# A change to a kernel

A Trainium2 kernel in raw Bass. Each change is traced through the code before it is run; then its result is given, and at the end why.

## The inputs

From the reference program:

~~~python
D_MODEL = 1024
BATCH = 1
SEQ = 256
DEPTH = 2
GRID_W = 64
D_GROUP = 256
N_GROUPS = 4
D_MIX = N_GROUPS * D_GROUP
HEAD_DIM = 64
CONV_A_WIDTH = 31
CONV_B_WIDTH = 3
SWA_Q_HEADS = D_GROUP // HEAD_DIM
SWA_KV_HEADS = 2
SWA_WINDOW = 128
SWA_BLOCK = 128
NA_HEADS = D_GROUP // HEAD_DIM
NA_KH_MAX = 8
NA_KW = 16
ROPE_THETA = 10000.0
EPS = 1e-6
NEG_INF = -1e30
SPLIT_SIZES = (
    D_GROUP, D_GROUP, D_GROUP,
    D_GROUP, D_GROUP, D_GROUP, D_GROUP,
    SWA_Q_HEADS * HEAD_DIM, SWA_KV_HEADS * HEAD_DIM,
    SWA_KV_HEADS * HEAD_DIM, D_GROUP,
    NA_HEADS * HEAD_DIM, NA_HEADS * HEAD_DIM,
    NA_HEADS * HEAD_DIM, D_GROUP,
)
D_IN = sum(SPLIT_SIZES)
D_MIX_2 = D_MODEL
FOX_WIDTH = D_MIX_2 // 4
DIL_WIDTH = D_MIX_2 // 4
HGRN_WIDTH = D_MIX_2 // 2
FOX_HEADS = FOX_WIDTH // HEAD_DIM
DIL_HEADS = DIL_WIDTH // HEAD_DIM
HGRN_EXPAND = 128
HGRN_HEADS = HGRN_WIDTH // HGRN_EXPAND
HGRN_VDIM = HGRN_WIDTH // HGRN_HEADS
HGRN_FDIM = HGRN_HEADS * HGRN_EXPAND
def setup_inputs(seed=0):
    out = dict(first_inputs(seed))
    for name, value in second_inputs(seed + 1).items():
        if name != "x":
            out[name + "_2"] = value
    return out
def setup_inputs(seed=0):
    import zlib
    import numpy as np
    out = dict(_drawn_inputs(seed))
    spreads = {}
    factors = {'conv_a_b': 4.641,
     'ln_a_g': 3.039,
     'ln_a_b': 8.0,
     'swa_sink': 8.0,
     'na_rpb': 5.955,
     'ffn1_norm_2': 4.644,
     'mix_norm_2': 4.104,
     'hgrn_lower_bounds_2': 31.968,
     'hgrn_out_norm_2': 22.678,
     'ffn2_norm_2': 5.581,
     'final_norm_2': 8.283}
    for name, (base, spread) in spreads.items():
        noise = np.random.default_rng([zlib.crc32(name.encode()), seed]).standard_normal(out[name].shape)
        drawn = base * np.exp(spread * noise) if base else spread * noise
        out[name] = jnp.asarray(drawn.astype(out[name].dtype))
    for name, factor in factors.items():
        out[name] = (out[name] * factor).astype(out[name].dtype)
    return out
~~~

## The kernel

This version passes the check below. Parts that the changes do not touch are left out, as marked.

~~~python
from contextlib import ExitStack
import numpy as np
import concourse.bass as bass
from concourse import mybir
F32 = mybir.dt.float32
F32R = mybir.dt.float32r
I32 = mybir.dt.int32
U8 = mybir.dt.uint8
ACT = mybir.ActivationFunctionType
ALU = mybir.AluOpType
X = mybir.AxisListType.X
P = 128
D = 1024
S = 256
KT = D // P
NT = S // P
DEPTH = 2
G = 256
HD = 64
NH = 4
# ... lines 21 to 23 left out
GRID_W = 64
GRID_ROWS = S // GRID_W
RPB_ROWS = 15
RPB_COLS = 31
NA_KW = 16
F = 2816
FT = F // P
RING = 3
# ... lines 32 to 40 left out
FF_COL = 3 * G
# ... lines 42 to 46 left out
NPROJ = 14
NWOUT = 4
LAYER_1 = NPROJ + NWOUT
FFN = FT + FT // 2
# ... lines 51 to 64 left out
C_ID, C_ROT1, C_SWAP, C_ROT2, C_COS, C_SIN, C_SWA, C_FOX, C_DIL, C_NA, C_FREQ, NCONST = (
    0, 128, 256, 384, 512, 768, 1024, 1536, 2048, 2560, 2624, 2626)
LEVELS = 7
# ... lines 68 to 95 left out
    for at, m in ((C_SWA, swa), (C_FOX, causal), (C_DIL, dil)):
# ... lines 97 to 109 left out
def stacks_kernel(nc, a, out):
    with ExitStack() as ctx:
# ... lines 112 to 115 left out
        def sem(name):
            return ctx.enter_context(nc.semaphore(name))
# ... lines 118 to 125 left out
        proj = sb("proj", [P, NPROJ, 2 * S])
# ... lines 127 to 130 left out
        tmp = sb("tmp", [P, 2 * S])
        y_f = sb("y_f", [P, 2 * S])
# ... lines 133 to 135 left out
        at_in = sb("at_in", [P, 2, NH, P])
        at_x = sb("at_x", [P, NH, P])
        cst = sb("cst", [P, NCONST])
        masks = sb("masks", [P, LEVELS + 1, P], U8)
        cos2 = sb("cos2", [P, S])
        sin2 = sb("sin2", [P, S])
# ... lines 142 to 147 left out
        sink_all = sb("sink_all", [P, DEPTH * NH])
        sink = sb("sink", [P, NH])
        foxb_all = sb("foxb_all", [NH, DEPTH])
        wff_all = sb("wff_all", [P, DEPTH, KT * NH])
# ... lines 152 to 158 left out
        minus_half = sb("minus_half", [P, 8])
# ... lines 160 to 163 left out
        bn_raw = sb("bn_raw", [P, NT, 6])
        bn = sb("bn", [P, NT, 2])
        ln_rstd = sb("ln_rstd", [P, NT])
# ... lines 167 to 171 left out
        conv_acc = wk[:, o1:o1 + 2 * S].rearrange("p (c w) -> p c w", c=2)
# ... lines 173 to 177 left out
        ident = cst[:, C_ID:C_ID + P]
# ... lines 179 to 189 stand in the diff
        aux = psum("aux", [P, 512])
        scratch = nc.dram_tensor("rpb_rows", (DEPTH * NH * RPB_ROWS, P), F32)
        shifted = nc.dram_tensor("rpb_shifted", (DEPTH * NH * RPB_ROWS, GRID_W, GRID_W), F32).ap()
        raw_in = [sem(f"raw_in{r}") for r in range(RING)]
# ... lines 194 to 198 left out
        rows_in, const_in = sem("rows_in"), sem("const_in")
        rpb_a, rpb_b = sem("rpb_a"), sem("rpb_b")
# ... lines 201 to 204 left out
        par_ready = sem("par_ready")
# ... lines 206 to 212 stand in the diff
        xn_ready = sem("xn_ready")
# ... lines 214 to 222 left out
        aux_written, aux_read = sem("aux_written"), sem("aux_read")
# ... lines 224 to 228 left out
        conv_ready = sem("conv_ready")
# ... lines 230 to 242 left out
        ho_ready, hms_ready, hon_ready = sem("ho_ready"), sem("hms_ready"), sem("hon_ready")
# ... lines 244 to 250 left out
        def rows_of(w, l):
            return w.rearrange("l (k p) c -> p l k c", p=P)[:, l]
        block = ctx.enter_context(nc.Block())
        @block.sync
        def _(sp):
# ... lines 256 to 261 left out
            def mixer(base, l, w_in, w_out, order, cols, wout):
                for i, name in enumerate(order):
                    src = rows_of(w_in, l)[:, :, cols[name]:cols[name] + G]
                    dst = w_raw[:, i % RING, :].rearrange("p (k c) -> p k c", k=KT)
                    load(base, 0, i, (dst[:, 0:4], src[:, 0:4]), (dst[:, 4:8], src[:, 4:8]))
                for j, g in enumerate(wout):
                    src = rows_of(w_out, l)
                    dst = w_raw[:, (NPROJ + j) % RING, :].rearrange("p (k c) -> p k c", k=2)
                    load(base, 0, NPROJ + j, (dst[:, 0], src[:, 2 * g]), (dst[:, 1], src[:, 2 * g + 1]))
            def ffn(base, l, wg, wu, wd):
                def gate_up(b, i, col):
                    dst = w_raw[:, i % RING, :].rearrange("p (k c) -> p k c", k=KT)
                    load(b, 0, i, (dst[:, :, 0:P], rows_of(wg, l)[:, :, bass.ds(col, P)]),
                         (dst[:, :, P:G], rows_of(wu, l)[:, :, bass.ds(col, P)]))
                def down(b, i, tile):
                    dst = w_raw[:, i % RING, :].rearrange("p (k c) -> p k c", k=2)
                    src = wd.rearrange("l (k p) c -> p l k c", p=P)[:, l]
# ... lines 279 to 289 left out
            with sp.Fori(0, DEPTH) as l:
                mixer(l * LAYER_1, l, a["w_in"], a["w_out"], ORDER_1, COLS_1, WOUT_1)
            with sp.Fori(0, DEPTH) as l:
                base = l * LAYER_2 + BASE_2
# ... lines 294 to 300 stand in the diff
                sp.wait_ge(out_ready, t + 1)
                sp.dma_start(out[0, t * P:(t + 1) * P, :], x[:, t, :]).then_inc(stored, 16)
            sp.wait_ge(stored, 16 * NT)
        @block.scalar
        def _(act):
            links = [0]
            def link(ins):
                links[0] += 1
                ins.then_inc(act_chain, 1)
                act.wait_ge(act_chain, links[0])
# ... lines 311 to 313 left out
            def round_hi(base, base3, i):
                r = i % RING
                act.wait_ge(raw_in[r], (base3 + i // RING) * 32 + 32)
                act.wait_ge(slot_done, base + i + 1)
                nc.scalar.activation(w_hi[:, r, :], w_raw[:, r, :], ACT.Copy).then_inc(hi_ready, 1)
            def norm(k, gk):
                for t in range(NT):
                    act.wait_ge(x_ready, k * 2 + t + 1)
                    nc.scalar.activation(xn[:, t, :], x[:, t, :], ACT.Square,
                                         accum_out=ss[:, t:t + 1]).then_inc(ss_ready, 1)
                if gk is None:
                    return
                for b in range(4):
                    act.wait_ge(xT_ready, gk * 4 + b + 1)
                    nc.scalar.activation(h_tile(h_hi, b), bank(b), ACT.Copy).then_inc(hhi_ready, 1)
# ... lines 329 to 331 left out
            def gate_tanh(p, g):
                act.wait_ge(gate_done, g + 1)
                nc.scalar.activation(tanh[:], proj[:, p, :], ACT.Tanh, scale=0.5).then_inc(tanh_ready, 1)
# ... lines 335 to 344 left out
            def pt_copy(un, u, mx):
                act.wait_ge(pt_written, un + u + 3)
                act.wait_ge(mix_written, mx + 1)
# ... lines 348 to 368 stand in the diff
            lb = parB_all[:, :, B_LB:B_LB + 4]
            nc.scalar.activation(hss.rearrange("p (l c) -> p l c", l=2), lb, ACT.Exp).then_inc(setup_act, 1)
            act.wait_ge(setup_dve, 2)
            nc.scalar.activation(parB_all[:, :, B_A:B_A + 4], parB_all[:, :, B_A:B_A + 4], ACT.Ln)
            nc.scalar.activation(parB_all[:, :, B_C1:B_C1 + 4], parB_all[:, :, B_C1:B_C1 + 4], ACT.Ln,
# ... lines 374 to 389 stand in the diff
                    round_hi(base, base3, i + RING)
                    if name == "a_v":
                        act.wait_ge(pj_read, l * NPROJ + i + 3)
                        gate_tanh(i, l * GATES_1 + gates)
                        gates += 1
                    if name in ("c_z", "d_z", "b_z", "a_z"):
                        act.wait_ge(pj_read, l * NPROJ + i + 3)
# ... lines 397 to 405 left out
                act.wait_ge(gate_done, l * GATES_1 + GATES_1 + 1)
# ... lines 407 to 420 stand in the diff
                    nc.scalar.activation(tmp_act[parity][:, 0:S], pj[:, parity, 0:S], ACT.Silu)
# ... lines 422 to 426 left out
                with act.Fori(0, FFN_TURNS) as j:
                    for i in range(2, 8):
                        s = (i - 2) // 3
                        if (i - 2) % 3 < 2:
# ... lines 431 to 437 stand in the diff
                pb2, fb = l * PROJ_2, l * (2 * FT)
                act.wait_ge(par_ready, l + DEPTH + 1)
# ... lines 440 to 445 stand in the diff
                    round_hi(mb, mb3, i + RING)
                    own_copy = pb2 + (2 * NPROJ + 2 * 1 + FT + i + 1)
# ... lines 448 to 471 left out
                    if 0 <= lv <= LEVELS:
# ... lines 473 to 475 left out
                        for side, src in ((1, fwd), (0, rev)):
                            ins = nc.scalar.activation(
                                ex.rearrange("p (n s h) -> p n s h", s=2, h=half_n)[:, :, side],
                                src.rearrange("p (n s h) -> p n s h", s=2, h=half_n)[:, :, side], ACT.Exp)
                        ins.then_inc(exp_ready, 1)
                    if SC_2 <= i < SC_2 + 4:
# ... lines 482 to 488 stand in the diff
                        load_gain(l * 3 + 5)
                ffn(l * 3 + 5, mb + LAYER_1, mb3 + LAYER_1 // RING, fb + FT)
            norm(DEPTH * 3 + 3, None)
        @block.vector
        def _(dve):
            links = [0]
            def link(ins):
                links[0] += 1
                ins.then_inc(dve_chain, 1)
                dve.wait_ge(dve_chain, links[0])
# ... lines 499 to 502 left out
            def split_lo(base, i):
                r = i % RING
                dve.wait_ge(hi_ready, base + i + 1)
                v.tensor_tensor(w_lo[:, r, :], w_raw[:, r, :], w_hi[:, r, :].bitcast(F32),
                                ALU.subtract).then_inc(lo_ready, 1)
# ... lines 508 to 519 left out
            def norm(k, gk):
                for _, ins in scaled(k, xn):
                    ins.then_inc(xn_ready, 1)
                for b in range(4):
                    dve.wait_ge(hhi_ready, gk * 4 + b + 1)
                    v.tensor_tensor(h_tile(h_lo, b), bank(b), h_tile(h_hi, b).bitcast(F32),
                                    ALU.subtract).then_inc(h_ready, 1)
# ... lines 527 to 563 left out
            def rotate(n, q, cos, sin, width, out):
# ... lines 565 to 567 left out
                dve.wait_ge(aux_written, n + 1)
                v.tensor_tensor(tmp[:, 0:w].rearrange(view, s=S), aux[:, 0:w].rearrange(view, s=S),
                                sin.unsqueeze(1).to_broadcast(shape), ALU.mult).then_inc(aux_read, 1)
                link(v.tensor_tensor(out.rearrange(view, s=S), q.rearrange(view, s=S),
                                     cos.unsqueeze(1).to_broadcast(shape), ALU.mult))
                dve.wait_ge(aux_read, n + 2)
                v.tensor_tensor(out, out, tmp[:, 0:w], ALU.add).then_inc(qk_ready, 1)
            dve.wait_ge(x_in, 16)
            dve.sem_inc(x_ready, 2)
            dve.sem_inc(lo_ready, 3)
            dve.sem_inc(sc_read, 1)
            dve.sem_inc(mix_read, 1)
            dve.sem_inc(aux_read, 1)
# ... lines 581 to 594 stand in the diff
            link(v.tensor_copy(parB_all[:, :, 0:B_ROWS],
                               aux[:, 2 * P:2 * P + DEPTH * B_ROWS].rearrange("p (l c) -> p l c", l=DEPTH)))
# ... lines 597 to 601 left out
            v.tensor_tensor(raw[1], raw[1], t0, ALU.subtract).then_inc(setup_dve, 1)
            dve.wait_ge(setup_act, 1)
# ... lines 604 to 612 left out
            for l in range(DEPTH):
                v.tensor_scalar(parB_all[:, l, B_A:B_A + 4], lb[l], LB_FLOOR, LN_SPLIT, ALU.max, ALU.max)
                v.tensor_scalar(parB_all[:, l, B_C1:B_C1 + 4], lb[l], LB_FLOOR, LN_SPLIT, ALU.max, ALU.min)
# ... lines 616 to 641 stand in the diff
                base, un, ax = l * LAYER_1, l * 4, [0]
                AX = lambda: l * AUX_1 + ax[0]
                def step_aux():
                    n = AX()
                    ax[0] += 1
                    return n
                v.tensor_copy(parA[:], parA_all[:, l, :])
                for s_, h in enumerate(HORDER):
                    v.tensor_copy(sink[:, s_:s_ + 1], sink_all[:, bass.ds(l * NH + h, 1)])
# ... lines 651 to 656 stand in the diff
                    for j in range(j0, j1):
                        for c in range(2):
                            w = parA[:, A_CW + 2 * j + c:A_CW + 2 * j + c + 1]
                            src = conv_in[:, c, j:j + S]
# ... lines 661 to 672 left out
                ix = {n: i for i, n in enumerate(ORDER_1)}
                two = "p (c s) -> p c s"
                def gated_y(u, kt):
# ... lines 676 to 679 left out
                    dve.wait_ge(aux_written, n + 1)
                    v.scalar_tensor_tensor(out=yv, in0=aux[:, 0:2 * P].rearrange("p (c s) -> p c s", s=P), scalar=0.5,
                                           in1=g[:, :, cols], op0=ALU.mult, op1=ALU.mult).then_inc(aux_read, 1)
                    dve.wait_ge(aux_read, n + 2)
                    split_y(yv, kt, cols, yc_ready if u < 2 else yd_ready, l * 2 + u % 2 + 1)
                lnx = proj[:, ix["a_v"], :].rearrange("p (t c) -> p t c", t=NT)
                for i, name in enumerate(ORDER_1):
                    if i == 7:
# ... lines 688 to 705 stand in the diff
                        gates += 1
                        if name == "a_v":
                            v.scalar_tensor_tensor(out=conv_in[:, :, PAD_A:PAD_A + S], in0=tanh[:].rearrange(two, s=S),
                                                   scalar=1.0, in1=proj[:, ix["a_u"], :].rearrange(two, s=S),
                                                   op0=ALU.add, op1=ALU.mult).then_inc(gate_done, 1)
                            dve.wait_ge(gate_done, l * GATES_1 + gates + 1)
                        else:
                            v.scalar_tensor_tensor(out=proj[:, i, :], in0=tanh[:], scalar=1.0, in1=proj[:, i, :],
# ... lines 714 to 719 stand in the diff
                        rotate(step_aux(), proj[:, ix["c_kv"], 0:S], cst[:, C_COS:C_COS + S],
                               cst[:, C_SIN:C_SIN + S], 1, kc[:, 0, :])
# ... lines 722 to 751 left out
                    if name == "b_z":
# ... lines 753 to 755 left out
                        split_y(y_f[:].rearrange(two, s=S), 2, slice(0, S), yb_ready, l + 1)
                    if 2 <= i < 12:
# ... lines 758 to 763 stand in the diff
                for c in range(2):
                    ins = v.tensor_scalar(conv_acc[:, c], aux[:, c * S:(c + 1) * S], parA[:, A_LG + c:A_LG + c + 1],
                                          parA[:, A_LB + c:A_LB + c + 1], ALU.mult, ALU.add)
                    ins.then_inc(aux_read if c else ln_half, 1)
                dve.wait_ge(aux_read, n + 2)
                dve.wait_ge(ln_half, l + 1)
                dve.sem_inc(ln_ready, 1)
                dve.wait_ge(ln_tanh, l + 1)
                ca = conv_acc.rearrange("p c w -> p (c w)")
                link(v.scalar_tensor_tensor(out=ca, in0=tanh[:], scalar=1.0, in1=ca, op0=ALU.add, op1=ALU.mult))
                link(v.scalar_tensor_tensor(out=y_f[:], in0=ca, scalar=0.25, in1=proj[:, ix["a_z"], :],
# ... lines 775 to 787 stand in the diff
                    link(v.tensor_tensor(yv, tmp_act[parity][:, 0:S], tmp_act[parity][:, S:2 * S], ALU.mult))
                    hi, lo = y_hi[:, g % 4, :], y_lo[:, g % 4, :]
                    link(v.tensor_copy(hi, yv))
                    v.tensor_tensor(lo, yv, hi.bitcast(F32), ALU.subtract).then_inc(prod_ready, 1)
# ... lines 792 to 794 left out
                with dve.Fori(0, FFN_TURNS) as j:
                    relink()
                    for i in range(2, 8):
                        s = (i - 2) // 3
                        if (i - 2) % 3 < 2:
                            g = 2 + 2 * s + (i - 2) % 3
# ... lines 801 to 807 stand in the diff
                base = l * LAYER_2 + BASE_2
# ... lines 809 to 812 left out
                v.tensor_tensor(wff_lo[:], wff_all[:, l, :], wff_hi[:].bitcast(F32), ALU.subtract).then_inc(par_ready, 1)
                pj2, fb = l * PROJ_2 + DEPTH * NPROJ, l * (2 * FT)
# ... lines 815 to 820 stand in the diff
                    n = l * AUX_2 + DEPTH * AUX_1 + ax2[0] - 1
                    dve.wait_ge(aux_written, n + 1)
                    dve.sem_inc(dve_step, 1)
                    return n
                def plain_y(u, kt):
                    next_aux()
                    cols = slice((u % 2) * P, (u % 2 + 1) * P)
                    src = aux[:, 0:2 * P].rearrange("p (c s) -> p c s", s=P)
                    split_y(src, kt, cols, yc_ready if u < 2 else yd_ready, l * 2 + 2 * DEPTH + u % 2 + 1)
                    dve.sem_inc(aux_read, 1)
# ... lines 831 to 845 left out
                for i, name in enumerate(ORDER_2):
# ... lines 847 to 907 left out
                    if 0 <= u < 4:
                        at = (C_FOX if u < 2 else C_DIL) + (u % 2) * S
# ... lines 910 to 919 left out
                for t in range(NT):
                    next_aux()
                    o = fwd[:, t * 512:(t + 1) * 512]
                    v.tensor_copy(o, aux[:]).then_inc(aux_read, 1)
                    dve.wait_ge(aux_read, l * AUX_2 + DEPTH * AUX_1 + ax2[0] + 1)
# ... lines 925 to 927 left out
                dve.sem_inc(ho_ready, 1)
                split_lo(mb, NPROJ + RING)
# ... lines 930 to 936 stand in the diff
                    dve.wait_ge(aux_read, l * AUX_2 + DEPTH * AUX_1 + ax2[0] + 1)
# ... lines 938 to 944 stand in the diff
            for _, ins in scaled(DEPTH * 3 + 3, x):
                ins.then_inc(out_ready, 1)
        @block.gpsimd
        def _(pool):
            g = nc.gpsimd
            links = [0]
            def link(ins):
                links[0] += 1
                ins.then_inc(pool_chain, 1)
                pool.wait_ge(pool_chain, links[0])
# ... lines 955 to 957 left out
            def inverse_root(out_, sums, scratch_, count, n, ready):
                link(g.tensor_scalar(scratch_, sums, 1.0 / count, EPS, ALU.mult, ALU.add))
                g.tensor_tensor(out_, scratch_, minus_half[:, 0:n], ALU.pow).then_inc(ready, 1)
            def norm(k):
                for t in range(NT):
                    c = slice(t, t + 1)
# ... lines 964 to 973 stand in the diff
            pool.wait_ge(rpb_b, 16)
# ... lines 975 to 984 stand in the diff
                            :, bass.ds(l * (NH * RPB_ROWS) + (h * RPB_ROWS + 7 - r), GRID_ROWS), :]
                        dst = na_bias[(r % 2) * GRID_W:(r % 2 + 1) * GRID_W, r // 2, s_, :]
                        pool.dma_start(dst.rearrange("p (a b) -> p a b", b=GRID_W), src).then_inc(bias_in, 16)
                pool.wait_ge(bias_in, l * 256 + 256)
                nb = na_bias.rearrange("p t h (a b) -> p (t h a) b", b=GRID_W)
                g.tensor_tensor(nb, nb, cst[:, C_NA:C_NA + GRID_W].unsqueeze(1).to_broadcast([P, 32, GRID_W]),
                                ALU.add).then_inc(bias_ready, 1)
# ... lines 992 to 998 stand in the diff
                norm(l * 3 + 4)
                for lv in range(LEVELS):
# ... lines 1001 to 1006 left out
                    g.tensor_tensor(f[:, :, 1], f[:, :, 1], f[:, :, 0, hn - 1:hn].to_broadcast(shape),
                                    ALU.add).then_inc(fr_ready, 1)
                pool.wait_ge(ho_ready, l + DEPTH + 1)
                pool.sem_inc(pool_step, 1)
# ... lines 1011 to 1014 left out
        def _(pe):
            t_ = nc.tensor
# ... lines 1017 to 1024 left out
            def project(base, i, q, bank, kind, between=None):
                hi, lo = slot(i, KT)
                pe.wait_ge(lo_ready, base + i + 4)
                pe.wait_ge(pj_read, q + 1)
                for half in range(2):
                    if half and between:
                        between()
                    fm = kind == "FM" or (kind == "KV" and half == 0)
                    if fm:
                        o = pj[:, bank, half * S:(half + 1) * S]
                        for kt in range(KT):
                            c = slice(half * P, (half + 1) * P)
                            ins = product(o, hi[:, kt, c], lo[:, kt, c], h_hi[:, kt, :], h_lo[:, kt, :],
                                          kt == 0, kt == KT - 1)
                        continue
                    for t in (range(NT) if kind == "KV" else [half]):
                        c = slice(P, G) if kind == "KV" else slice(0, G)
                        n = P if kind == "KV" else G
                        at = S + t * P if kind == "KV" else t * G
                        for kt in range(KT):
                            tt = slice(t * P, (t + 1) * P)
                            ins = product(pj[:, bank, at:at + n], h_hi[:, kt, tt], h_lo[:, kt, tt],
                                          hi[:, kt, c], lo[:, kt, c], kt == 0, kt == KT - 1)
                ins.then_inc(slot_done, 1)
            def tm_sum(base, i, first, last, kts, between=None):
                hi, lo = slot(i, 2)
                for b in range(4):
                    if b == 2 and between:
                        between()
                    t, half = b // 2, b % 2
                    for kk in range(2):
                        tt = slice(t * P, (t + 1) * P)
                        c = slice(half * 512, (half + 1) * 512)
                        ins = product(big[:, b, :], y_hi[:, kts + kk, tt], y_lo[:, kts + kk, tt],
                                      hi[:, kk, c], lo[:, kk, c], first and kk == 0, last and kk == 1)
                    if last and b < 3:
                        ins.then_inc(acc_done, 1)
                ins.then_inc(slot_done, 1)
                if last:
                    pe.wait_ge(slot_done, base + i + 4)
                    pe.sem_inc(acc_done, 1)
            def norm(k, gk):
                for b in range(4):
                    if b % 2 == 0:
                        pe.wait_ge(xn_ready, gk * 2 + b // 2 + 1)
                    for j in range(4):
                        kt = (b % 2) * 4 + j
                        ins = t_.transpose(big[:, b, j * P:(j + 1) * P], xn[:, b // 2, kt * P:(kt + 1) * P], ident)
                    ins.then_inc(xT_ready, 1)
                pe.wait_ge(h_ready, gk * 4 + 4)
# ... lines 1075 to 1109 left out
            with pe.Fori(0, DEPTH) as l:
                base, un = l * LAYER_1, l * 4
                n_aux = [0]
                ix = {n: i for i, n in enumerate(ORDER_1)}
                def aux_free():
                    pe.wait_ge(aux_read, l * AUX_1 + n_aux[0] + 1)
                    n_aux[0] += 1
                pe.wait_ge(par_ready, l + 1)
                norm(l, l)
                for i, name in enumerate(ORDER_1):
                    kind = {"c_kv": "KV", "d_v": "TM"}.get(name, "FM")
                    def second_key():
# ... lines 1122 to 1136 stand in the diff
                        pe.wait_ge(pj_read, l * NPROJ + ix[src] + 3)
                        for c in range(2 if i == 4 else 1):
                            ins = t_.matmul(aux[:, c * S:(c + 1) * S], rot1, proj[:, ix[src], c * S:(c + 1) * S],
                                            start=True, stop=True)
                        ins.then_inc(aux_written, 1)
                    u = i - SC_1
                    if 0 <= u < 4:
                        def half(b, h):
                            return b[(h % 2) * HD:(h % 2 + 1) * HD]
                        if u < 2:
                            pe.wait_ge(aux_read, l * AUX_1 + 4)
# ... lines 1148 to 1162 left out
                    if 0 <= u - 3 < 4:
                        aux_free()
                        pe.wait_ge(mix_read, l * 4 + u - 3 + 2)
# ... lines 1166 to 1184 stand in the diff
                project(base, 1, q + 1, 1, "FM")
# ... lines 1186 to 1207 left out
            with pe.Fori(0, DEPTH) as l:
# ... lines 1209 to 1212 left out
                mb, mq, n_aux2, ax0 = base + FFN, q2 + FT, [0], l * AUX_2 + DEPTH * AUX_1
# ... lines 1214 to 1216 left out
                def aux_free():
                    pe.wait_ge(aux_read, ax0 + n_aux2[0] + 1)
                    n_aux2[0] += 1
# ... lines 1220 to 1225 left out
                for i, name in enumerate(ORDER_2):
# ... lines 1227 to 1273 left out
                    if i in (7, 8):
                        aux_free()
                        src = ix["dq" if i == 7 else "dk"]
# ... lines 1277 to 1281 left out
                    if 0 <= u - 3 < 4:
# ... lines 1283 to 1286 left out
                        ins.then_inc(aux_written, 1)
                def hgrn_out(t):
                    aux_free()
                    for h in range(NH):
                        vh = [proj[:, ix["hi0"] + h // 2, tk * S + (h % 2) * P:tk * S + (h % 2 + 1) * P] for tk in range(2)]
                        o = aux[:, h * P:(h + 1) * P]
                        if t == 1:
                            t_.matmul(o, at_x[:, h, :], vh[0], start=True, stop=False, skip_group_check=True)
                        ins = t_.matmul(o, at_in[:, t, h, :], vh[t], start=t == 0, stop=True, skip_group_check=True)
                    ins.then_inc(aux_written, 1)
                def w_out(j, between=None):
                    grp = WOUT_2[j]
                    pe.wait_ge(lo_ready, mb + NPROJ + j + 4)
                    sem_, value = [(yc_ready, l * 2 + 2 * DEPTH + 2), (yd_ready, l * 2 + 2 * DEPTH + 2),
# ... lines 1301 to 1308 stand in the diff
                    aux_free()
# ... lines 1310 to 1313 left out
                    ins.then_inc(aux_written, 1)
# ... lines 1315 to 1320 left out
def kernel(**inputs):
# ... lines 1322 to 1324 left out
    consts, masks = constants()
# ... lines 1326 to 1344 left out
~~~

## The check

Each version is built for the chip and then run in the instruction-level simulator with its race detector on. The run must end, and the outputs must be finite and agree with the reference within bounds. A version can fail by a data race, a semaphore race, a deadlock, NaN or inf, wrong values, a read of memory that it has not written, or a refusal by the build. The simulator fills memory that was never written with NaN and refuses most reads of bytes that still belong to an earlier tile.

## Change 1, to the kernel above

~~~diff
--- before.py
+++ after.py
@@ -179,11 +179,13 @@
         rot1 = cst[:, C_ROT1:C_ROT1 + P]
         swap = cst[:, C_SWAP:C_SWAP + P]
         rot2 = cst[:, C_ROT2:C_ROT2 + P]
-        pos_i = proj[:, 0, 0:S].bitcast(I32)
-        angle, turns = proj[:, 1, 0:S], proj[:, 2, 0:S]
-        masks_in = proj[:, 4:6, :].rearrange("p a b -> p (a b)").rearrange("p (m t) -> p m t", t=P)
-        FIRST_CONSTS = 16 * 3
-        CONSTS = 16 * (5 + DEPTH)
+        padded = y_f[0:DEPTH * NH * RPB_ROWS, 0:P]
+        pos_i = y_f[:, S:2 * S].bitcast(I32)
+        part_of = y_f[:, 0:S].rearrange("p (a b) -> p a b", b=P)
+        angle, turns = at_x[:, 0:2, :], at_x[:, 2:4, :]
+        masks_in = at_in[:].rearrange("p a b c -> p (a b) c")
+        FIRST_CONSTS = 16 * 4
+        CONSTS = 16 * (4 + DEPTH)
         pj = psum("pj", [P, 2, 512])
         big = psum("big", [P, 4, 512])
         mix = psum("mix", [P, 512])
@@ -206,7 +208,8 @@
         dve_chain = sem("dve_chain")
         act_chain = sem("act_chain")
         pool_chain = sem("pool_chain")
-        setup_act, setup_dve, setup_pool = sem("setup_act"), sem("setup_dve"), sem("setup_pool")
+        setup_act, setup_dve = sem("setup_act"), sem("setup_dve")
+        angles_ready, sines_ready = sem("angles_ready"), sem("sines_ready")
         x_ready = sem("x_ready")
         ss_ready = sem("ss_ready")
         rstd_ready = sem("rstd_ready")
@@ -294,7 +297,7 @@
                 ffn(base, l, a["ffn1_w_gate_2"], a["ffn1_w_up_2"], a["ffn1_w_down_2"])
                 mixer(base + FFN, l, a["w_in_2"], a["w_out_2"], ORDER_2, COLS_2, WOUT_2)
                 ffn(base + FFN + LAYER_1, l, a["ffn2_w_gate_2"], a["ffn2_w_up_2"], a["ffn2_w_down_2"])
-            for r in range(RING):
+            for r in range(RING - 1):
                 sp.wait_ge(lo_ready, SLOTS + r + 1)
                 sp.sem_inc(raw_in[r], 32)
             for t in range(NT):
@@ -348,21 +351,23 @@
                 nc.scalar.activation(pT[:], big[:, 2:4, :].rearrange("p a b -> p (a b)"), ACT.Copy).then_inc(pt_read, 1)
             def load_gain(k):
                 act.dma_start(gain[:], a["gains"][k].partition_broadcast(P)).then_inc(gain_in, 16)
+            def load_rest():
+                act.dma_start(cst[:, C_COS:NCONST], a["consts"][:, C_COS:NCONST]).then_inc(const_in, 16)
+                act.dma_start(pos_i, a["positions_2"][0].partition_broadcast(P)).then_inc(const_in, 16)
+                for dst, src in (
+                        (masks_in, a["masks"]),
+                        (foxb_all[:], a["fox_forget_bias_2"].rearrange("l h -> h l"))):
+                    act.dma_start(dst, src, allow_slow_non_contiguous=True).then_inc(const_in, 16)
+                for l in range(DEPTH):
+                    act.dma_start(wff_all[:, l, :].rearrange("p (k c) -> p k c", k=KT),
+                                  rows_of(a["w_in_2"], l)[:, :, FF_COL:FF_COL + NH]).then_inc(const_in, 16)
             act.dma_start(x[:], a["x"][0].rearrange("(t p) d -> p t d", p=P)).then_inc(x_in, 16)
             act.dma_start(rows[0:A_ROWS, 0:DEPTH, :], a["rows_1"].rearrange("l r p -> r l p")).then_inc(rows_in, 16)
             act.dma_start(rows[0:DEPTH * B_ROWS, DEPTH, :], a["rows_2"]).then_inc(rows_in, 16)
             act.dma_start(cst[:, 0:C_COS], a["consts"][:, 0:C_COS]).then_inc(rows_in, 16)
+            act.dma_start(sink_all[:], a["swa_sink"].rearrange("l h -> (l h)").partition_broadcast(P)
+                          ).then_inc(rows_in, 16)
             load_gain(0)
-            act.dma_start(cst[:, C_COS:NCONST], a["consts"][:, C_COS:NCONST]).then_inc(const_in, 16)
-            act.dma_start(pos_i, a["positions_2"][0].partition_broadcast(P)).then_inc(const_in, 16)
-            for dst, src in (
-                    (masks_in, a["masks"]),
-                    (sink_all[:], a["swa_sink"].rearrange("l h -> (l h)").partition_broadcast(P)),
-                    (foxb_all[:], a["fox_forget_bias_2"].rearrange("l h -> h l"))):
-                act.dma_start(dst, src, allow_slow_non_contiguous=True).then_inc(const_in, 16)
-            for l in range(DEPTH):
-                act.dma_start(wff_all[:, l, :].rearrange("p (k c) -> p k c", k=KT),
-                              rows_of(a["w_in_2"], l)[:, :, FF_COL:FF_COL + NH]).then_inc(const_in, 16)
             act.sem_inc(pj_read, 2)
             act.sem_inc(pt_read, 1)
             act.wait_ge(setup_dve, 1)
@@ -374,16 +379,15 @@
                                  scale=1.0 / LN_SPLIT)
             nc.scalar.activation(parB_all[:, :, B_L1M:B_L1M + 4], parB_all[:, :, B_L1M:B_L1M + 4],
                                  ACT.Ln).then_inc(setup_act, 1)
-            for i in range(RING):
+            for i in range(RING - 1):
                 round_hi(0, 0, i)
-            act.wait_ge(setup_dve, 3)
-            nc.scalar.activation(sin2[:], sin2[:], ACT.Sin)
-            nc.scalar.activation(cos2[:], cos2[:], ACT.Sin).then_inc(setup_act, 1)
+            load_rest()
             with act.Fori(0, DEPTH) as l:
                 relink()
                 base, base3, un = l * LAYER_1, l * (LAYER_1 // RING), l * 4
                 act.wait_ge(par_ready, l + 1)
                 norm(l, l)
+                round_hi(base, base3, RING - 1)
                 gates = 0
                 for i, name in enumerate(ORDER_1):
                     copy_out(base, i, i)
@@ -407,14 +411,18 @@
                 act.wait_ge(ln_ready, l + 1)
                 nc.scalar.activation(tanh[:], conv_acc.rearrange("p c w -> p (c w)"), ACT.Tanh,
                                      scale=0.5).then_inc(ln_tanh, 1)
-                for j in range(1, NWOUT):
+                for j in range(1, NWOUT - 1):
                     round_hi(base, base3, NPROJ + j + RING)
+            act.wait_ge(angles_ready, 1)
+            nc.scalar.activation(sin2[:], sin2[:], ACT.Sin)
+            nc.scalar.activation(cos2[:], cos2[:], ACT.Sin).then_inc(sines_ready, 1)
             norm(DEPTH, None)
             act.wait_ge(x_ready, 2 * DEPTH + 4)
             load_gain(DEPTH + 1)
             def ffn(k, base, base3, pbase):
                 norm(k, k - 1)
                 load_gain(k + 1)
+                round_hi(base, base3, RING - 1)
                 def evacuate(b, pb, i, g, parity):
                     act.wait_ge(slot_done, b + i + 4)
                     act.wait_ge(prod_ready, pb + g + 1)
@@ -431,7 +439,6 @@
                             g = 2 + 2 * s + (i - 2) % 3
                             evacuate(base + 6 * j, pbase + 4 * j, i, g, g % 2)
                         round_hi(base + 6 * j, base3 + 2 * j, i + RING)
-                round_hi(base, base3, FFN - 1 + RING)
             with act.Fori(0, DEPTH) as l:
                 relink()
                 base, base3 = l * LAYER_2 + BASE_2, l * (LAYER_2 // RING) + BASE_2 // RING
@@ -440,6 +447,7 @@
                 ffn(l * 3 + 3, base, base3, fb)
                 norm(l * 3 + 4, l * 3 + 3)
                 mb, mb3, un = base + FFN, base3 + FFN // RING, l * 4 + 8
+                round_hi(mb, mb3, RING - 1)
                 gates = 0
                 for i, name in enumerate(ORDER_2):
                     copy_out(mb, i, i)
@@ -482,7 +490,7 @@
                         softmax_exp(un, i - SC_2, False)
                     if SC_2 + 1 <= i < SC_2 + 5:
                         pt_copy(un, i - SC_2 - 1, l * 4 + 8 + i - SC_2 - 1)
-                for jj in range(NWOUT):
+                for jj in range(NWOUT - 1):
                     round_hi(mb, mb3, NPROJ + jj + RING)
                     if jj == 0:
                         act.wait_ge(mix_written, l * 4 + 8 + 5)
@@ -581,14 +589,11 @@
             dve.sem_inc(gate_done, 1)
             dve.sem_inc(prod_ready, 2)
             dve.sem_inc(xq_ready, 1)
-            v.memset(minus_half[:], -0.5).then_inc(setup_pool, 1)
             for c in range(2):
                 v.memset(conv_in[:, c, 0:PAD_A], 0.0)
                 v.memset(conv_in[:, c, PAD_A + S:WA], 0.0)
                 v.memset(cb_in[:, c, 0:1], 0.0)
                 v.memset(cb_in[:, c, S + 1:S + 2], 0.0)
-            v.memset(at_in[:, 0], 0.0)
-            link(v.memset(at_in[:, 1], 0.0))
             dve.wait_ge(par_T, 1)
             for l in range(DEPTH):
                 v.tensor_copy(parA_all[:, l, :], aux[:, l * P:l * P + A_ROWS])
@@ -616,26 +621,11 @@
                 v.tensor_scalar(parB_all[:, l, B_KS:B_KS + 4], lb[l], -0.5, 0.5, ALU.mult, ALU.add)
                 ins = v.tensor_scalar(parB_all[:, l, B_L1M:B_L1M + 4], lb[l], -1.0, 1.0, ALU.mult, ALU.add)
             ins.then_inc(setup_dve, 1)
-            dve.wait_ge(const_in, CONSTS)
-            v.tensor_copy(masks[:], masks_in)
-            link(v.tensor_copy(angle, pos_i))
-            link(v.tensor_scalar(angle, angle, cst[:, C_FREQ:C_FREQ + 1], None, ALU.mult))
-            for dst, quarter in ((sin2, 0.0), (cos2, 0.25)):
-                link(v.tensor_scalar(turns, angle, 1.0 / (2 * np.pi), quarter, ALU.mult, ALU.add))
-                link(v.tensor_scalar(turns, turns, 12582912.0, None, ALU.add))
-                link(v.tensor_scalar(turns, turns, -12582912.0, None, ALU.add))
-                link(v.scalar_tensor_tensor(out=dst[:], in0=turns, scalar=-6.28125, in1=angle, op0=ALU.mult, op1=ALU.add))
-                for part in (-0.0019350051879882812, -3.0199159819e-07):
-                    link(v.scalar_tensor_tensor(out=dst[:], in0=turns, scalar=part, in1=dst[:], op0=ALU.mult, op1=ALU.add))
-                link(v.tensor_scalar(dst[:], dst[:], 2 * np.pi * quarter, None, ALU.add))
-                link(v.tensor_scalar(dst[:], dst[:], 3.1415925, -3.1415925, ALU.min, ALU.max))
-            dve.sem_inc(setup_dve, 1)
             dve.wait_ge(setup_act, 2)
             la, c1 = parB_all[:, :, B_A:B_A + 4], parB_all[:, :, B_C1:B_C1 + 4]
             link(v.tensor_tensor(la, la, c1, ALU.add))
             link(v.tensor_tensor(c1, parB_all[:, :, B_L1M:B_L1M + 4], la, ALU.subtract))
-            dve.wait_ge(rpb_b, 16)
-            for i in range(RING):
+            for i in range(RING - 1):
                 split_lo(0, i)
             with dve.Fori(0, DEPTH) as l:
                 relink()
@@ -651,6 +641,7 @@
                 link(v.memset(bn_raw[:], 0.0))
                 v.tensor_scalar(parA[:, A_CW:A_CB], parA[:, A_CW:A_CB], 0.5, None, ALU.mult).then_inc(par_ready, 1)
                 norm(l, l)
+                split_lo(base, RING - 1)
                 def own(i):
                     dve.wait_ge(pj_read, l * NPROJ + i + 3)
                 def taps(j0, j1):
@@ -688,18 +679,6 @@
                         n = step_aux()
                         dve.wait_ge(aux_written, n + 1)
                         v.tensor_copy(kc[:, 1, :], aux[:, 0:S]).then_inc(aux_read, 1)
-                    if i == 13:
-                        n = step_aux()
-                        dve.wait_ge(aux_written, n + 1)
-                        for t in range(NT):
-                            link(v.bn_stats(bn_raw[:, t, :], aux[:, t * S:(t + 1) * S]))
-                            link(v.bn_aggr(bn[:, t, :], bn_raw[:, t, :]))
-                        v.tensor_copy(ln_rstd[:], bn[:, :, 1]).then_inc(ho_ready, 1)
-                        dve.wait_ge(hms_ready, l + 1)
-                        for t in range(NT):
-                            ins = v.tensor_scalar(lnx[:, t, :], aux[:, t * S:(t + 1) * S], bn[:, t, 0:1],
-                                                  ln_rstd[:, t:t + 1], ALU.subtract, ALU.mult)
-                        ins.then_inc(aux_read, 1)
                     split_lo(base, i + RING)
                     if name in ("a_v", "c_z", "d_z", "b_z", "a_z"):
                         dve.wait_ge(tanh_ready, l * GATES_1 + gates + 1)
@@ -714,6 +693,7 @@
                                                    op0=ALU.add, op1=ALU.mult).then_inc(gate_done, 1)
                             dve.wait_ge(gate_done, l * GATES_1 + gates + 1)
                     if i == 4:
+                        dve.wait_ge(const_in, CONSTS)
                         rotate(step_aux(), proj[:, ix["c_q"], :], cst[:, C_COS:C_COS + S], cst[:, C_SIN:C_SIN + S],
                                2, proj[:, ix["c_q"], :])
                     if i == 5:
@@ -758,6 +738,17 @@
                         taps((i - 2) * TAPS_A // 10, (i - 1) * TAPS_A // 10)
                     if i == 11:
                         dve.sem_inc(conv_ready, 1)
+                n = step_aux()
+                dve.wait_ge(aux_written, n + 1)
+                for t in range(NT):
+                    link(v.bn_stats(bn_raw[:, t, :], aux[:, t * S:(t + 1) * S]))
+                    link(v.bn_aggr(bn[:, t, :], bn_raw[:, t, :]))
+                v.tensor_copy(ln_rstd[:], bn[:, :, 1]).then_inc(ho_ready, 1)
+                dve.wait_ge(hms_ready, l + 1)
+                for t in range(NT):
+                    ins = v.tensor_scalar(lnx[:, t, :], aux[:, t * S:(t + 1) * S], bn[:, t, 0:1],
+                                          ln_rstd[:, t:t + 1], ALU.subtract, ALU.mult)
+                ins.then_inc(aux_read, 1)
                 split_lo(base, NPROJ + RING)
                 n = step_aux()
                 dve.wait_ge(aux_written, n + 1)
@@ -775,13 +766,15 @@
                                             op0=ALU.mult, op1=ALU.mult))
                 split_y(y_f[:].rearrange(two, s=S), 0, slice(0, S), ya_ready, l + 1)
                 assert ax[0] == AUX_1
-                for j in range(1, NWOUT):
+                for j in range(1, NWOUT - 1):
                     split_lo(base, NPROJ + j + RING)
                 add_to_x(l, 1.0)
+            dve.wait_ge(sines_ready, 1)
             for _, ins in scaled(DEPTH, x):
                 ins.then_inc(x_ready, 1)
             def ffn(k, section, base, pjb, pb):
                 norm(k, k - 1)
+                split_lo(base, RING - 1)
                 def activation(pj_n, g, parity):
                     dve.wait_ge(pj_read, pj_n + 3)
                     yv = y_f[:, parity * S:(parity + 1) * S]
@@ -801,7 +794,6 @@
                             activation(pjb + 4 * j + g, g, g % 2)
                         split_lo(base + 6 * j, i + RING)
                 relink()
-                split_lo(base, FFN - 1 + RING)
                 add_to_x(section, 0.5)
             with dve.Fori(0, DEPTH) as l:
                 relink()
@@ -815,6 +807,7 @@
                 ffn(l * 3 + 3, l * 3 + DEPTH, base, pj2, fb)
                 norm(l * 3 + 4, l * 3 + 3)
                 mb, un, ax2 = base + FFN, l * 4 + 2 * 4, [0]
+                split_lo(mb, RING - 1)
                 ix = {n: i for i, n in enumerate(ORDER_2)}
                 def next_aux():
                     ax2[0] += 1
@@ -930,7 +923,6 @@
                 dve.wait_ge(hms_ready, l + DEPTH + 1)
                 v.tensor_tensor(fwd.rearrange("p (g e) -> p g e", e=P), fwd.rearrange("p (g e) -> p g e", e=P),
                                 hrs.unsqueeze(2).to_broadcast([P, 8, P]), ALU.mult).then_inc(hon_ready, 1)
-                split_lo(mb, NPROJ + 1 + RING)
                 for q in range(2):
                     next_aux()
                     v.tensor_tensor(y_f[:], aux[:], proj[:, ix["hg0"] + q, :], ALU.mult).then_inc(aux_read, 1)
@@ -938,7 +930,7 @@
                     split_y(y_f[:].rearrange("p (c s) -> p c s", s=S), 4 + 2 * q, slice(0, S),
                             yh_ready, l * 2 + q + 1)
                 assert ax2[0] == AUX_2, ax2
-                for j in (2, 3):
+                for j in (1, 2):
                     split_lo(mb, NPROJ + j + RING)
                 add_to_x(l * 3 + DEPTH + 1, 1.0)
                 ffn(l * 3 + 5, l * 3 + DEPTH + 2, mb + LAYER_1, pj2 + FT + NPROJ, fb + FT)
@@ -964,10 +956,27 @@
                     pool.wait_ge(ss_ready, k * 2 + t + 1)
                     pool.sem_inc(pool_step, 1)
                     inverse_root(rstd[:, c], ss[:, c], ms[:, c], D, 1, rstd_ready)
-            padded = tmp[0:DEPTH * NH * RPB_ROWS, 0:P]
-            g.memset(padded, 0.0).then_inc(setup_pool, 1)
-            pool.wait_ge(setup_pool, 2)
-            pool.dma_start(tmp[0:DEPTH * NH * RPB_ROWS, 48:48 + RPB_COLS],
+            link(g.memset(minus_half[:], -0.5))
+            norm(0)
+            pool.wait_ge(const_in, CONSTS)
+            g.tensor_copy(masks[:], masks_in)
+            sin_, cos_ = (b[:].rearrange("p (a b) -> p a b", b=P) for b in (sin2, cos2))
+            link(g.tensor_copy(angle, pos_i.rearrange("p (a b) -> p a b", b=P)))
+            g.memset(at_in[:], 0.0)
+            link(g.tensor_scalar(angle, angle, cst[:, C_FREQ:C_FREQ + 1], None, ALU.mult))
+            for dst, quarter in ((sin_, 0.0), (cos_, 0.25)):
+                link(g.tensor_scalar(turns, angle, 1.0 / (2 * np.pi), quarter, ALU.mult, ALU.add))
+                link(g.tensor_scalar(turns, turns, 12582912.0, None, ALU.add))
+                link(g.tensor_scalar(turns, turns, -12582912.0, None, ALU.add))
+                link(g.tensor_copy(dst, angle))
+                for part in (-6.28125, -0.0019350051879882812, -3.0199159819e-07):
+                    link(g.tensor_scalar(part_of, turns, part, None, ALU.mult))
+                    link(g.tensor_tensor(dst, dst, part_of, ALU.add))
+                link(g.tensor_scalar(dst, dst, 2 * np.pi * quarter, None, ALU.add))
+                link(g.tensor_scalar(dst, dst, 3.1415925, -3.1415925, ALU.min, ALU.max))
+            pool.sem_inc(angles_ready, 1)
+            link(g.memset(padded, 0.0))
+            pool.dma_start(padded[:, 48:48 + RPB_COLS],
                            a["na_rpb"].rearrange("l h r c -> (l h r) c")).then_inc(rpb_a, 16)
             pool.wait_ge(rpb_a, 16)
             pool.dma_start(scratch.ap(), padded).then_inc(rpb_b, 16)
@@ -975,10 +984,8 @@
             pool.dma_start(shifted, bass.AP(scratch, 63, [[P, DEPTH * NH * RPB_ROWS], [-1, GRID_W], [1, GRID_W]])
                            ).then_inc(rpb_a, 16)
             pool.wait_ge(rpb_a, 32)
-            pool.wait_ge(const_in, CONSTS)
             with pool.Fori(0, DEPTH) as l:
                 relink()
-                norm(l)
                 for s_, h in enumerate(HORDER):
                     for r in range(GRID_ROWS):
                         src = shifted.rearrange("n c k -> c n k")[
@@ -992,7 +999,7 @@
                 pool.wait_ge(ho_ready, l + 1)
                 pool.sem_inc(pool_step, 1)
                 inverse_root(ln_rstd[:], ln_rstd[:], ms, 1.0, NT, hms_ready)
-            norm(DEPTH)
+                norm(l + 1)
             with pool.Fori(0, DEPTH) as l:
                 relink()
                 norm(l * 3 + 3)
@@ -1122,15 +1129,7 @@
                         aux_free()
                         pe.wait_ge(qk_ready, l * 2 + 2)
                         t_.matmul(aux[:, 0:S], swap, kc[:, 0, :], start=True, stop=True).then_inc(aux_written, 1)
-                    def conv_to_tm():
-                        aux_free()
-                        pe.wait_ge(conv_ready, l + 1)
-                        for t in range(NT):
-                            for c in range(2):
-                                at = t * S + c * P
-                                ins = t_.transpose(aux[:, at:at + P], conv_acc[:, c, t * P:(t + 1) * P], ident)
-                        ins.then_inc(aux_written, 1)
-                    project(base, i, l * NPROJ + i, i % 2, kind, {7: second_key, 13: conv_to_tm}.get(i))
+                    project(base, i, l * NPROJ + i, i % 2, kind, second_key if i == 7 else None)
                     if i in (4, 5):
                         aux_free()
                         src = "c_q" if i == 4 else "c_kv"
@@ -1166,19 +1165,27 @@
                         for c in range(2):
                             ins = t_.transpose(aux[:, c * P:(c + 1) * P], o_tm[:, c * P:(c + 1) * P], ident)
                         ins.then_inc(aux_written, 1)
+                def conv_to_tm():
+                    aux_free()
+                    pe.wait_ge(conv_ready, l + 1)
+                    for t in range(NT):
+                        for c in range(2):
+                            at = t * S + c * P
+                            ins = t_.transpose(aux[:, at:at + P], conv_acc[:, c, t * P:(t + 1) * P], ident)
+                    ins.then_inc(aux_written, 1)
+                def ln_to_fm():
+                    aux_free()
+                    lnx = proj[:, ix["a_v"], :].rearrange("p (t c) -> p t c", t=NT)
+                    for t in range(NT):
+                        for c in range(2):
+                            at = c * S + t * P
+                            ins = t_.transpose(aux[:, at:at + P], lnx[:, t, c * P:(c + 1) * P], ident)
+                    ins.then_inc(aux_written, 1)
                 for j, grp in enumerate(WOUT_1):
                     sem_, per = [(ya_ready, 1), (yb_ready, 1), (yc_ready, 2), (yd_ready, 2)][grp]
                     pe.wait_ge(sem_, l * per + per)
                     pe.wait_ge(lo_ready, base + NPROJ + j + 4)
-                    tm_sum(base, NPROJ + j, j == 0, j == NWOUT - 1, 2 * grp)
-                    if j == 0:
-                        aux_free()
-                        lnx = proj[:, ix["a_v"], :].rearrange("p (t c) -> p t c", t=NT)
-                        for t in range(NT):
-                            for c in range(2):
-                                at = c * S + t * P
-                                ins = t_.transpose(aux[:, at:at + P], lnx[:, t, c * P:(c + 1) * P], ident)
-                        ins.then_inc(aux_written, 1)
+                    tm_sum(base, NPROJ + j, j == 0, j == NWOUT - 1, 2 * grp, {0: conv_to_tm, 1: ln_to_fm}.get(j))
             def ffn(k, base, q, pb):
                 norm(k, k - 1)
                 project(base, 0, q, 0, "FM")
@@ -1301,8 +1308,8 @@
                                    (yh_ready, l * 2 + 1), (yh_ready, l * 2 + 2)][grp]
                     pe.wait_ge(sem_, value)
                     tm_sum(mb, NPROJ + j, j == 0, j == NWOUT - 1, 2 * grp, between)
-                hgrn_out(0)
-                w_out(0, lambda: hgrn_out(1))
+                w_out(0, lambda: hgrn_out(0))
+                hgrn_out(1)
                 w_out(1)
                 pe.wait_ge(hon_ready, l + 1)
                 for q in range(2):
~~~

### Trace

1. Hunks, in order:
- Views: `padded`, `pos_i`, `part_of` in `y_f`; `angle`, `turns` in `at_x`; `masks_in` in `at_in`; the two DMA totals.
- Semaphores: `setup_pool` out; `angles_ready`, `sines_ready` in.
- SP tail: `raw_in` bumped for RING-1 slots.
- ACT setup: `load_rest()` moved later, sink load moved to `rows_in`, two rounds in place of three, Sin moved after the first loop.
- ACT layers: item 2 rounded after each section's norm; tail rounds shortened.
- DVE setup: memsets of `minus_half` and `at_in`, the angle chain, and the `rpb_b` wait out.
- DVE layer 1: `split_lo(base, RING-1)`, `const_in` wait at i==4, layer-norm block moved past the projection loop.
- DVE second stack: same slot shift, split of item 18 moved.
- Pool: memset, `norm(0)`, masks and angles, padded table, `norm(l + 1)`.
- PE: `conv_to_tm` into the `tm_sum` of j=0, `ln_to_fm` into j=1, `hgrn_out(0)` inside `w_out(0)`, `hgrn_out(1)` after it.

2. DMA totals. `rows_in` receives two row loads, `cst[:, 0:C_COS]` and the sink: 4 × 16 = 64 = `16 * 4`. `const_in` receives cst tail, positions, masks, fox bias and DEPTH wff loads: (4 + 2) × 16 = 96 = `16 * (4 + DEPTH)`. Both waits take full totals, so no mixed partial completions can meet them. The PE wait on `FIRST_CONSTS` is left out; DVE is printed waiting `par_T` before copying `sink_all`.

3. View shapes. `at_in` is [128, 2, 4, 128], giving 8 × 128 fp32, which is LEVELS + 1 = 8 masks. `at_x[:, 0:2, :]` is 2 × 128, matching `pos_i` rearranged and `part_of`. `padded` is 120 partitions × 128, exactly `scratch`. All the new Pool operands are SBUF, so the Trainium skill's ban on PSUM for GpSimd is respected. Positions are still converted from I32, and masks to U8, by a copy.

4. Does Pool erase the masks too soon? `g.tensor_copy(masks[:], masks_in)` is followed by `link(g.tensor_copy(angle, ...))`, then `g.memset(at_in[:], 0.0)`. The link waits for a Pool instruction issued after the masks copy. Both mask accesses cover the same partitions, and what orders the memset after the masks copy is that link; the Trainium skill's warning concerns a different core's partitions. The memset itself precedes further linked operations and then `pool.sem_inc(angles_ready, 1)`. ACT waits that, raises `sines_ready`, and DVE waits it before the second stack, where the later users of `at_in`, `masks`, `sin2`, `cos2` stand.

5. Angle arithmetic. `angle` is written, linked, scaled, linked. For each dst: turns with quarter 0 or 0.25, rounding constant added and removed, then three products of `turns` written to `part_of` and added to dst. Every dependent pair has a link. The product with 6.28125 is short enough to be exact for modest turns, and splitting each operation into a product and a sum leaves the same reduction. Quarter × 2π and the clamp follow. Does anything then use an unevaluated sine? ACT applies Sin after `angles_ready`; DVE waits `sines_ready`. Closed. Layer 1 rotates with `cst[:, C_COS...]`, guarded by the new wait at i==4.

6. `y_f` in the first stack. Pool writes `part_of`, then `padded`; a DMA fills `padded[:, 48:79]`, another reads it under `rpb_b`. DVE no longer waits `rpb_b`, yet at `b_z` it uses `y_f`. What orders them? Pool waits `rpb_b`, `rpb_a` 32 and `bias_in` before raising `bias_ready`. A consumer of `bias_ready` before `b_z` closes it. Position: `rotate` at 4 and 5 and `second_key` at 7 make three aux uses, and units u<2 wait `aux_read` 4, so scores start around 7 and the biased units two later. The gates are written as c_z, d_z, b_z, a_z, which suggests `b_z` near the end. ORDER_1 and the `bias_ready` wait are left out, so this remains an open risk, not a finding. The final `y_f[:]` write in the layer follows `hms_ready`, which Pool raises after all of it.

7. `tmp` is freed of the table, so `rotate` has no conflict with it. `minus_half` is written and linked by Pool before its first `inverse_root`.

8. Pool order. `norm(0)`, then l=0 ends with `norm(1)`, l=1 with `norm(2)` = `norm(DEPTH)`. Does the bias load of layer 1 overwrite `na_bias` in use? `norm(1)` waits `ss_ready` 3 and 4 for the new x, before the next load. Closed. `norm(0)` before `const_in` cannot block DVE's first norm, and ACT issues `load_rest()` before its own norm.

9. Slots, layer 1, base 0. Setup rounds 0, 1; after norm item 2; the loop gives 3..16; tail j=1,2 gives 18, 19. The printed deletions leave item 17 where it was for ACT, and DVE has `split_lo(base, NPROJ + RING)`. Next base 18 starts with item 2 = 20. Item 20 needs `slot_done` 21, which is 3 seeds plus 18 done: item 17 finished. The DVE order is identical: 0,1 | 2 | 3..16 | 17 | 18,19.

10. Slots, FFN: 33 items. Rounds for 3, 4 come ahead of the loop, the loop with 5 turns gives 5..34, and the old extra was 35. Now 33, 34 are the next section's 0 and 1 and 35 its 2. Mixer 2: ACT jj=0,1,2 gives 17, 18, 19; DVE gives 17 then j=1,2 gives 18, 19. At the end only SLOTS+0 and +1 are rounded, matching SP's `range(RING - 1)`. Every `base` is a multiple of 3 (18, 33), so `raw_in` levels stay right. Item 2 is split before PE's third project in each section; PE's norm and items 0, 1 need no more. No cycle.

11. PE first stack, end of layer. After the last unit's aux use, `tm_sum` j=0 runs banks 0, 1, then `conv_to_tm` takes aux with `aux_free()` and `conv_ready` (raised at i==11). DVE has left its loop and takes that as its next `step_aux`. Aux order on both sides: units, conv, ln. It raises `ho_ready`, waits `hms_ready`, writes `lnx`, raises `aux_read`. DVE then needs hi 17, hence `slot_done` of item 14, which PE raises at the end of j=0 with no need of DVE's split 17.

12. j=1 needs item 15's lo, split at i=12, then `ln_to_fm` waits `aux_read`, set by `lnx`. If `WOUT_1[1]` were group 0, PE would wait `ya_ready` before the transpose that feeds it. WOUT_1 is left out; group 0 depends on the layer norm, so last is its natural place, and nothing printed shows otherwise. The aux transposes sit between products to `big`, in another bank, so accumulation flags are untouched.

13. Second stack. `w_out(0)` waits item 14's lo and a y semaphore, then `hgrn_out(0)`, then banks 2, 3, then `hgrn_out(1)`. DVE takes t=0 then t=1 in that order. Split 17 comes after t=1; it needs item 14 done, which precedes `hgrn_out(1)`. Removing split 18 before the q loop holds up nothing: w_out(2), (3) need items 16, 17, and item 18 belongs to the FFN. Of the earlier items, ACT's round 18 waits only for item 15. The contents of WOUT_2 are left out; a first group from c or d needs nothing from hgrn.

14. Weighing. No printed line yields a certain fault. The riskiest new access is the Pool and DMA use of `y_f` against DVE's `b_z` product, expected to close through `bias_ready`; second is the group order in WOUT_1. The slot shift and the aux order agree on all engines. The forecast is a pass, with a `y_f` data race as the main alternative.

Verdict before the run: it passes the check (chance of passing: 80 in 100).

### Result

The version passed the check.

## Why change 1 passed

A near version read memory that it had not written, or went out of bounds:

~~~text
RuntimeError: Attempt to read data for sbuf tensor sink_all (id: 34) accessed memory that's uninitialized
~~~

From that version to this one:

~~~diff
--- before.py
+++ after.py
@@ -185,6 +185,6 @@
         angle, turns = at_x[:, 0:2, :], at_x[:, 2:4, :]
         masks_in = at_in[:].rearrange("p a b c -> p (a b) c")
-        FIRST_CONSTS = 16 * 3
-        CONSTS = 16 * (5 + DEPTH)
+        FIRST_CONSTS = 16 * 4
+        CONSTS = 16 * (4 + DEPTH)
         pj = psum("pj", [P, 2, 512])
         big = psum("big", [P, 4, 512])
@@ -357,5 +357,4 @@
                 for dst, src in (
                         (masks_in, a["masks"]),
-                        (sink_all[:], a["swa_sink"].rearrange("l h -> (l h)").partition_broadcast(P)),
                         (foxb_all[:], a["fox_forget_bias_2"].rearrange("l h -> h l"))):
                     act.dma_start(dst, src, allow_slow_non_contiguous=True).then_inc(const_in, 16)
@@ -367,4 +366,6 @@
             act.dma_start(rows[0:DEPTH * B_ROWS, DEPTH, :], a["rows_2"]).then_inc(rows_in, 16)
             act.dma_start(cst[:, 0:C_COS], a["consts"][:, 0:C_COS]).then_inc(rows_in, 16)
+            act.dma_start(sink_all[:], a["swa_sink"].rearrange("l h -> (l h)").partition_broadcast(P)
+                          ).then_inc(rows_in, 16)
             load_gain(0)
             act.sem_inc(pj_read, 2)
@@ -693,4 +694,5 @@
                             dve.wait_ge(gate_done, l * GATES_1 + gates + 1)
                     if i == 4:
+                        dve.wait_ge(const_in, CONSTS)
                         rotate(step_aux(), proj[:, ix["c_q"], :], cst[:, C_COS:C_COS + S], cst[:, C_SIN:C_SIN + S],
                                2, proj[:, ix["c_q"], :])
~~~

The removed DVE block held `dve.wait_ge(const_in, CONSTS)`, and in the old order that wait also covered `sink_all`. DVE reads it on the first trip of the layer loop: `v.tensor_copy(sink[:, s_:s_ + 1], sink_all[:, bass.ds(l * NH + h, 1)])`. The wait that change 1 puts at `i == 4` comes later than this read.

The passing version issues the sink load among the first DMAs and counts it on `rows_in`, with `FIRST_CONSTS = 16 * 4`. DVE waits `par_T` in setup. The wait using `FIRST_CONSTS` and the line raising `par_T` are left out, so the chain from the load to `par_T` is likely, not printed.

The near version kept the load in `load_rest()`, on `const_in`, after the two `round_hi` calls, and counted 48 on `rows_in`. No printed wait then stands between that load and the DVE copy. The message names `sink_all` as read uninitialized; it does not name the reader, which is likely this copy. The rule comes from the code and the message: moving a wait away uncovers every buffer that it covered, unless another wait that also covers that buffer still precedes its first use.

The other moves hold by traced counts: the slot order 0, 1 | 2 | 3..16 | 17 | 18, 19 agrees on ACT and DVE, and `sines_ready` stands before the second stack.

The trace in hindsight. The forecast was right. Step 2 decided it: 4 × 16 = 64 and 6 × 16 = 96 recount correctly, and it saw `par_T` ahead of the sink copy. It did not say that the removed `const_in` wait used to guard that copy, and step 14 ranked `y_f` as the riskiest place instead. 

Step 2 rests on the unprinted `FIRST_CONSTS` wait, step 6 on ORDER_1 and the `bias_ready` wait, step 10 on FFN_TURNS, step 12 on WOUT_1 and step 13 on WOUT_2. The pass settles, for the simulator, the `y_f` doubt of step 6 and the group-order doubts of steps 12 and 13; a chip was not run.

To carry over. When a setup block with a shared DMA wait is moved or removed, list every buffer that the wait covered and find, for each, the wait that now covers it and precedes its first use.
